# Two-layer transformer with MLA, windowed and neighbourhood attention, SSD, and MLP

A Trainium2 kernel in Tile, and a series of changes to it. Each change is traced through the code, then its result is given.

The kernel runs two layers, each with a modulated norm, an input projection, three attention branches, an SSD branch, an output projection and an MLP. Every `dense` call takes weights split into a high and a low part, forms three matmul products in a `t` bank of PSUM, and lets Scalar or Vector evacuate the bank. Activations live in the 40 `u` slots of `up`; the weights of `dense` pass through the three slots of each of the `wr`, `wh` and `wl` tags; score banks use the four `s` banks. `merge` interleaves branch generators by weighted progress, and `more` feeds the `todo` steps of `mod_sums`, which compute the modulation vectors, between projections. Semaphores and slot waits follow from the traced reads and writes, with the slots of one tag granted in the order of their first writes in the code.

## The inputs

The reference program's inputs, by name, type and shape:

~~~text
x: float32 [1, 512, 1024]
c: float32 [1, 1024]
ctx: float32 [1, 256, 1024]
c_ctx: float32 [1024]
w_mod: float32 [2, 1024, 6144]
b_mod: float32 [2, 6144]
g_norm1: float32 [2, 1024]
w_in: float32 [2, 1024, 2728]
na_rpb: float32 [2, 4, 15, 31]
swa_sink: float32 [2, 4]
mla_g_q: float32 [2, 256]
mla_g_kv: float32 [2, 128]
mla_w_uq: float32 [2, 256, 384]
mla_w_ukv: float32 [2, 128, 512]
ssd_conv_w: float32 [2, 5, 768]
ssd_conv_b: float32 [2, 768]
ssd_dt_bias: float32 [2, 2, 4]
ssd_a_log: float32 [2, 2, 4]
ssd_d: float32 [2, 4]
ssd_g_norm: float32 [2, 256]
w_out: float32 [2, 1024, 1024]
g_norm2: float32 [2, 1024]
w_mlp1: float32 [2, 1024, 4096]
w_mlp2: float32 [2, 4096, 1024]
g_final: float32 [1024]
~~~

## The kernel

This version passes the check below. Parts that the changes do not touch are left out, as marked.

~~~python
from contextlib import ExitStack, nullcontext
import concourse.bass as bass
import concourse.tile as tile
from concourse import mybir
from concourse._compat import with_exitstack
F32 = mybir.dt.float32
F32R = mybir.dt.float32r
I32 = mybir.dt.int32
AF = mybir.ActivationFunctionType
ALU = mybir.AluOpType
AX = mybir.AxisListType
P = 128
KD = 8
SEQ = 512
CTX = 256
T = SEQ + CTX
DEPTH = 2
EPS = 1e-6
BIG = 1e30
GW = 64
GH = 8
IN_BLOCKS = (
    [("xbc", i, 1952 + 128 * i) for i in range(6)]
    + [("z", i, 1696 + 128 * i) for i in range(2)]
    + [("cq", i, 1280 + 128 * i) for i in range(2)]
    + [("ckv", 0, 1536)]
    + [("sq", i, 768 + 128 * i) for i in range(2)]
    + [("sk", 0, 1024)]
    + [("nq", i, 128 * i) for i in range(2)]
    + [("nk", i, 256 + 128 * i) for i in range(2)]
)
BLK = {(g, i): n for n, (g, i, _) in enumerate(IN_BLOCKS)}
NB = 424
VEC = {}
_at = 0
for _n, _w in (("b_mod", 48), ("g1", 8), ("g2", 8), ("gf", 8), ("g_q", 2), ("g_kv", 1), ("conv_b", 6),
               ("conv_w", 30), ("ssd_g", 2), ("d_skip", 2), ("sink", 4), ("a_log", 8), ("dt_bias", 8)):
    VEC[_n] = (_at, _at + _w)
    _at += _w
NVEC = _at
MPROJ = 3
LOWU = (0, 0)
LOWD = (0, 0)
MV = (2, 1)
NU = 40
OS, OM, ON, OD = 0, 2, 4, 6
REUSE = 2
SUMS = 0
CTXQ = 0
AFTER = 1
WARM = 32
NAHEAD = (3, 5)
PACE = (6, 6, 6)
NRM = ((1, 1), (0, 0))
LATE = 0
SSDN = (11, 11)
OUTN = (13, 13)
MLAN = (0, 3)
PROJN = (6, 11)
CONVN = (11, 12)
BACK = (0, 1, 0, 2, 1, 2, 1, 1)
PVM = 1
SLAG = 0
SHARE = ((0.6, 0.8, 0.9), (0.6, 0.7, 0.8))
SR = (1, 1, 1)
QORD = (0, 1, 2)
QF = 1
NQ = 2
ECE = (1,)
WTE = 0
WAE = 0
PN = (1, 3)
RS = (0.723552284, -3.06928058, 2.75650997, -0.653713922, 0.893529892)
CON = {}
# ... lines 75 to 79 left out
NCON = _at
NFIRST = CON["sel"][1]
@with_exitstack
def kernel_body(ctx: ExitStack, tc: tile.TileContext, D: dict, out: bass.AP, dbg=None):
    nc = tc.nc
    V = nc.vector
    A = nc.scalar
    G = nc.gpsimd
    PE = nc.tensor
    counter = [0]
    def nm(s):
        counter[0] += 1
        return f"{s}_{counter[0]}"
    cp = ctx.enter_context(tc.tile_pool(name="cp", bufs=1))
    wp = ctx.enter_context(tc.tile_pool(name="wp", bufs=3))
    up = ctx.enter_context(tc.tile_pool(name="up", bufs=NU))
    kp = ctx.enter_context(tc.tile_pool(name="kp", bufs=1))
    sp = ctx.enter_context(tc.tile_pool(name="sp", bufs=2))
    ps_s = ctx.enter_context(tc.tile_pool(name="ps_s", bufs=4, space=bass.MemoryType.PSUM))
    ps_t = ctx.enter_context(tc.tile_pool(name="ps_t", bufs=4, space=bass.MemoryType.PSUM))
    def unit(tag, name, dtype=F32):
        if tag == "u":
            return up.tile([P, T], dtype, tag="u", name=name)
        return kp.tile([P, 776], dtype, tag=tag, name=name, bufs={"pr": 4, "pT": 3, "q": 4}[tag])
    def pss():
        return ps_s.tile([P, 512], F32, tag="s", name=nm("pS"))
    def pst():
        return ps_t.tile([P, 512], F32, tag="t", name=nm("pt"))
    con = cp.tile([P, NCON], F32, tag="con", name="con")
# ... lines 109 to 111 left out
    ones = cp.tile([P, P], F32, tag="ones", name="ones")
    V.memset(ones, 1.0)
    zero = cp.tile([P, 1], F32, tag="zero", name="zero")
    V.memset(zero, 0.0)
    vecs = []
    for l in range(DEPTH):
        t = cp.tile([P, NVEC], F32, tag=f"vec{l}", name=f"vec{l}")
        G.dma_start(t, D["vec"][l])
        vecs.append({k: t[:, a:b] for k, (a, b) in VEC.items()})
        vecs[l]["conv"] = t[:, VEC["conv_b"][0]:VEC["conv_w"][1]]
    craw = cp.tile([P, KD, 2], F32, tag="craw", name="craw")
    nc.sync.dma_start(craw, D["cT"])
    cact = cp.tile([P, KD, 32], F32, tag="cact", name="cact")
    V.memset(cact, 0.0)
    cth = cp.tile([P, KD, 2], F32, tag="cth", name="cth")
    A.activation(cth, craw, AF.Tanh, scale=0.5)
    V.tensor_scalar(craw, craw, 0.5, None, ALU.mult)
    V.scalar_tensor_tensor(cact[:, :, 0:2], cth, 1.0, craw, ALU.add, ALU.mult)
    mods = [cp.tile([P, 48, 2], F32, tag=f"mod{l}", name=f"mod{l}") for l in range(DEPTH)]
    gsc = [cp.tile([P, 2, KD, 2], F32, tag=f"gsc{l}", name=f"gsc{l}") for l in range(DEPTH)]
    def scales(l, i):
        g = gsc[l][:, i]
        V.tensor_scalar(g, mods[l][:, 8 + 24 * i:16 + 24 * i, :], 1.0, None, ALU.add)
        V.tensor_tensor(g, g, vecs[l][f"g{i + 1}"][:, :, None].to_broadcast([P, KD, 2]), ALU.mult)
    def mod_sums(l, b0=0):
        steps = []
        for at in range(b0, 48, 6):
            nb = min(6, 48 - at)
            box = []
            for k in range(KD):
                def step(at=at, W=nb * P, k=k, box=box):
                    w = (wp.tile([P, T], F32, tag="wr", name=nm("wm")) if l else unit("u", nm("wm")))[:, :W]
                    nc.sync.dma_start(w, D["w_mod"][l, k * P:(k + 1) * P, at * P:at * P + W])
                    if k == 0:
                        box.extend(unit("pT" if l else "u", nm("ma"))[:, :W] for _ in range(2))
                    for i, a in enumerate(box):
                        if k == 0:
                            V.tensor_scalar(a, w, cact[:, k, i:i + 1], None, ALU.mult)
                        else:
                            V.scalar_tensor_tensor(a, w, cact[:, k, i:i + 1], a, ALU.mult, ALU.add)
                    if k == KD - 1:
                        ps, n = pst(), W // 2
                        for g in range(4):
                            PE.matmul(ps[32 * g:32 * g + 32, 0:n], ones[:, 0:32],
                                      box[g // 2][:, (g % 2) * n:(g % 2) * n + n], start=True, stop=True)
                        box[:] = [unit("q", nm("msb"))]
                        A.copy(box[0][:, 0:n], ps[:, 0:n])
                steps.append(step)
            def turned(at=at, nt=nb // 2, box=box):
                pt = pst()
                for t in range(nt):
                    PE.transpose(pt[:, t * P:(t + 1) * P], box[0][:, t * P:(t + 1) * P], ident)
                mv = mods[l][:, at:at + 2 * nt, :]
                src = pt[:, 0:nt * P].rearrange("p (t r x c) -> p x t r c", t=nt, r=2, x=2)[:, :, :, :, 0]
                b = vecs[l]["b_mod"][:, at:at + 2 * nt]
                for x in range(2):
                    V.tensor_tensor(mv[:, nt * x:nt * x + nt, :], src[:, x],
                                    b[:, nt * x:nt * x + nt, None].to_broadcast([P, nt, 2]), ALU.add)
                for i in range(2):
                    if at < 16 + 24 * i <= at + 2 * nt:
                        scales(l, i)
            steps.append(turned)
        return steps
    def split_w(raw, shape, pool, th, tl, bufs=None, low=V):
        kw = {"bufs": bufs} if bufs else {}
        wh = pool.tile(shape, F32R, tag=th, name=nm(th), **kw)
        wl = pool.tile(shape, F32R, tag=tl, name=nm(tl), **kw)
        A.copy(wh, raw)
        low.tensor_tensor(wl, raw, wh.bitcast(F32), ALU.subtract)
        return wh, wl
    def load_w(src, nk, low=V):
        raw = wp.tile([P, nk, P], F32, tag="wr", name=nm("wr"))
        nc.sync.dma_start(raw, src)
        return split_w(raw, [P, nk, P], wp, "wh", "wl", low=low)
    def segs_of(full):
        return [(0, 0, SEQ), (1, SEQ, CTX)] if full else [(0, 0, SEQ)]
    def dense(src, acts, segs, evac, ks=range(KD), w=None, low=V):
        k0, nk = min(ks), max(ks) - min(ks) + 1
        wh, wl = w or load_w(src[:, k0:k0 + nk, :], nk, low)
        for s, c0, n in segs:
            ps = pst()
            mm = [(wh, 0, k) for k in ks] + [(wl, 0, k) for k in ks] + [(wh, 1, k) for k in ks]
            for i, (w, a, k) in enumerate(mm):
                PE.matmul(ps[:, :n], w[:, k - k0, :], acts[k][a][:, c0:c0 + n],
                          start=i == 0, stop=i == len(mm) - 1)
            evac(s, c0, n, ps[:, :n])
        return wh, wl
    def merge(*gens):
        gens = [[g, 0, n] for g, n in gens]
        while gens:
            g = min(gens, key=lambda x: (x[1] + 0.5) / x[2])
            try:
                next(g[0])
                g[1] += 1
            except StopIteration:
                gens.remove(g)
    def rsqrt_small(y, ss, n, tag):
        v = sp.tile([P, n], F32, tag=tag + "v", name=nm("rsv"))
        q = sp.tile([P, n], F32, tag=tag + "q", name=nm("rsq"))
# ... lines 211 to 217 left out
    def rstd_col(sq, width, n_feat, bank=pst):
        nt = width // P
        pst_ = bank()
        for t in range(nt):
            for i, x in enumerate(sq):
                PE.matmul(pst_[:, t:t + 1], x[:, t * P:(t + 1) * P], ones[:, 0:1], start=i == 0,
                          stop=i == len(sq) - 1)
        ss = sp.tile([P, nt], F32, tag=f"ss{nt}", name=nm("ss"))
        V.tensor_scalar(ss, pst_[:, :nt], 1.0 / n_feat, EPS, ALU.mult, ALU.add)
        rs = sp.tile([P, nt], F32, tag=f"rs{nt}", name=nm("rs"))
        rsqrt_small(rs, ss, nt, f"r{nt}")
        return rs
    def bcast(rs, width, bank=pst):
        pb = bank()
        for t in range(width // P):
            PE.transpose(pb[:, t * P:(t + 1) * P], rs[:, t:t + 1].to_broadcast([P, P]), ident)
        return pb
    def norm_seg(h, c0, n, order, acts, gs=None, shift=None, r=0, scale=None, final=None):
        cs = slice(c0, c0 + n)
        sq = []
        for i, d in enumerate(order):
            q = unit("q", nm("sq"))
            A.activation(q[:, :n], h[d][:, cs], AF.Square)
            if scale is not None:
                A.activation(h[d][:, cs], h[d][:, cs], AF.Copy, scale=scale[:, d:d + 1])
            if 0 < i < KD - (LATE if scale is None else 2):
                G.tensor_tensor(sq[0][:, :n], sq[0][:, :n], q[:, :n], ALU.add)
            else:
                sq.append(q)
            yield
        rs = rstd_col(sq, n, 1024)
        yield
        pb = bcast(rs, n)
        yield
        if final is not None:
            for d in order:
                final(d, cs, pb[:, :n])
                yield
            return
        if not acts:
            acts.extend((unit("u", nm("ah"), F32R), unit("u", nm("al"), F32R)) for _ in range(KD))
        for d in range(KD):
            t = unit("pr", nm("xn"))
# ... lines 261 to 270 left out
    def split_o(o, pieces):
        ah, al = unit("u", nm("oh"), F32R), unit("u", nm("ol"), F32R)
        return (ah, al), [lambda cs=slice(c0, c0 + n): (
            A.copy(ah[:, cs], o[:, cs]),
            V.tensor_tensor(al[:, cs], o[:, cs], ah[:, cs].bitcast(F32), ALU.subtract)) for _, c0, n in pieces]
    def split_all(o, pieces):
        parts, steps = split_o(o, pieces)
        for f in steps:
            f()
        return parts
    def dump(name, a):
        if dbg is not None and name in dbg:
            nc.sync.dma_start(dbg[name], a)
    turn = [0.0, 0.74]
    def evac(dst, src):
        turn[0] += turn[1]
        if turn[0] >= 1.0:
            turn[0] -= 1.0
            A.copy(dst, src)
        else:
            V.tensor_copy(dst, src)
    anchors = []
    LAG = 2
    def behind(fn, lag=LAG):
        if len(anchors) >= lag:
            with tc.issue_after(anchors[-lag]):
                fn()
        else:
            fn()
    def attend(q, k, parts, sinks, vt, put, sgn=-1.0, paired=False):
# ... lines 301 to 303 left out
        m2 = sp.tile([P, 2], F32, tag="m2", name=nm("m2"), bufs=4)
        s2 = sp.tile([P, 2], F32, tag="s2", name=nm("s2"), bufs=4)
        def terms(a):
            if not isinstance(q[a], tuple):
                return [(q[a], k[a])]
            return [(q[a][0], k[a][0]), (q[a][1], k[a][0]), (q[a][0], k[a][1])]
        ats = ([], [])
        if paired:
            off, prev = 0, None
            for k0, n, tab in parts:
                if off == 0 or off + n - b0 > 512:
                    banks, b0 = (pss(), pss()), off
                dst = [banks[a][:, off - b0:off - b0 + n] for a in range(2)]
                nmm = len(terms(0))
                for i in range(nmm):
                    for a in range(2):
                        x, y = terms(a)[i]
                        with (tc.issue_after(prev.ins) if prev else nullcontext()):
                            prev = PE.matmul(dst[a], x, y[:, k0:k0 + n], start=i == 0, stop=i == nmm - 1)
                for a in range(2):
                    ats[a].append((dst[a], off, n, tab))
                off += n
        else:
            for a in range(2):
                off = 0
                for k0, n, tab in parts:
                    if off == 0 or off + n - b0 > 512:
                        bank, b0 = pss(), off
                    dst = bank[:, off - b0:off - b0 + n]
                    mm = terms(a)
                    for i, (x, y) in enumerate(mm):
                        PE.matmul(dst, x, y[:, k0:k0 + n], start=i == 0, stop=i == len(mm) - 1)
                    ats[a].append((dst, off, n, tab))
                    off += n
        for a in range(2):
            pr = unit("pr", nm("pr"))
            at = ats[a]
            mcol = m2[:, a:a + 1]
            if tabs:
                first = BIG if sinks is None else sinks[a]
                for i, (ps, o0, n, tab) in enumerate(reversed(at)):
                    V.tensor_tensor_reduce(pr[:, o0:o0 + n], ps,
                                           zero.to_broadcast([P, n]) if tab is None else tab[a], -sgn,
                                           first if i == 0 else m2x, ALU.add, ALU.min,
                                           mcol if i == len(at) - 1 else (m2x := sp.tile([P, 1], F32, tag="m2x", name=nm("mx"), bufs=4)))
                src = pr[:, :off]
            else:
                ps = at[0][0]
                if sgn < 0:
                    V.tensor_reduce(mcol, ps[:, :off], AX.X, ALU.min)
                else:
                    V.tensor_reduce(mcol, ps[:, :off], AX.X, ALU.max, negate=True)
                if sinks is not None:
                    V.tensor_tensor(mcol, mcol, sinks[a], ALU.min)
                src = ps[:, :off]
            A.activation(pr[:, :off], src, AF.Exp, scale=-1.0 if tabs else sgn, bias=mcol, accum_out=s2[:, a:a + 1])
            if sinks is not None:
                e1 = sp.tile([P, 1], F32, tag="e1", name=nm("e1"), bufs=4)
                A.activation(e1, sinks[a], AF.Exp, scale=-1.0, bias=mcol)
                V.tensor_tensor(s2[:, a:a + 1], s2[:, a:a + 1], e1, ALU.add)
            V.reciprocal(s2[:, a:a + 1], s2[:, a:a + 1])
            if NRM[(not tabs) + 0][a]:
                V.tensor_scalar(pr[:, :off], pr[:, :off], s2[:, a:a + 1], None, ALU.mult)
            else:
                A.activation(pr[:, :off], pr[:, :off], AF.Copy, scale=s2[:, a:a + 1])
            probs.append(pr)
        pts = []
        for a in range(2):
            pT = unit("pT", nm("pT"))
            for g0 in range(0, nkt, 4):
                n = min(4, nkt - g0)
                pt = pst()
                for i in range(n):
                    PE.transpose(pt[:, i * P:(i + 1) * P], probs[a][:, (g0 + i) * P:(g0 + i + 1) * P], ident)
                evac(pT[:, g0 * P:(g0 + n) * P], pt[:, :n * P])
            pts.append(pT)
        pv = pt[:, 384:512] if PVM and nkt % 4 else pst()
        for t in range(nkt):
            for a in range(2):
                last_mm = PE.matmul(pv[64 * a:64 * a + 64, :P], vt(a, t), pts[a][:, t * P:(t + 1) * P],
                                    start=t == 0, stop=t == nkt - 1)
        anchors.append(last_mm.ins)
        put(pv[:, :P])
    dp = ctx.enter_context(tc.tile_pool(name="dp", bufs=1, space=bass.MemoryType.DRAM))
    h = []
    for d in range(KD):
        t = unit("u", nm("h"))
        (nc.sync, nc.scalar)[d % 2].dma_start(t[:, :SEQ], D["hT"][d * P:(d + 1) * P, :SEQ])
        h.append(t)
    todo = mod_sums(0, 16)
    def more(n=1):
        for _ in range(n):
            if todo:
                todo.pop(0)()
    hold_src = [D["hT"][d * P:(d + 1) * P, :] for d in range(KD)]
    acts = []
    oscr = [dp.tile([KD, P, 2, KD, P], F32, tag=f"oscr{l}", name=nm("oscr")) for l in range(DEPTH)]
    def split_ahead(l):
        def step(d):
            parts = load_w(D["w_out"][l, d], KD)
            for i, x in enumerate(parts):
                G.dma_start(oscr[l][d, :, i], x.bitcast(F32))
        return [lambda d=d: step(d) for d in range(KD)]
    fetched = [0]
    def fetch_o(l, d, k0, nk):
        fetched[0] += 1
        w = wp.tile([P, 2, nk, P], F32R, tag=("wr", "wh", "wl")[fetched[0] % 3], name=nm("wo"))
        nc.sync.dma_start(w.bitcast(F32), oscr[l][d, :, :, k0:k0 + nk, :])
        return w[:, 0], w[:, 1]
    def first_mod(d):
        ps = pst()
        for k in range(KD):
            if k % 3 == 0:
                w = unit("u", nm("wm"))
                nk = min(3, KD - k)
                nc.sync.dma_start(w[:, :nk * 256], D["w_mod0"][d, :, k:k + nk, :].rearrange("p k c -> p (k c)"))
            g = k % 4
            PE.matmul(ps[32 * g:32 * g + 32, 0:256], cact[:, k, :], w[:, (k % 3) * 256:(k % 3) * 256 + 256],
                      start=k < 4, stop=k >= 4)
        m = unit("q", nm("msb"))
        A.copy(m[:, 0:256], ps[:, 0:256])
        yield
        pt = ps[:, 256:260]
        for i in range(2):
            PE.matmul(pt[:, 2 * i:2 * i + 2], m[:, i * P:(i + 1) * P], cv["sel"], start=True, stop=True)
        mv = mods[0][:, 0:16, :].rearrange("p (i d) r -> p i d r", i=2)[:, :, d, :]
        b = vecs[0]["b_mod"][:, 0:16].rearrange("p (i d) -> p i d", i=2)[:, :, d]
# ... lines 431 to 433 left out
    def first_norm(load_b, lat, ctx_):
        pbs = unit("u", nm("pbs"))
        gs, shift = gsc[0][:, 0], mods[0][:, 0:8, :]
        def squares(c0, n, tag):
            acc, late = None, []
            for d in range(KD):
                q = unit(tag, nm("sq"))
# ... lines 441 to 445 left out
                else:
                    late.append(q)
            return [acc, *late]
        def modulate(d, s, c0, n):
            cs = slice(c0, c0 + n)
            t = unit("pr", nm("xn"))
            V.scalar_tensor_tensor(t[:, :n], h[d][:, cs], gs[:, d, s:s + 1], pbs[:, cs], ALU.mult, ALU.mult)
            A.activation(acts[d][0][:, cs], t[:, :n], AF.Identity, bias=shift[:, d, s:s + 1])
            V.scalar_tensor_tensor(acts[d][1][:, cs], t[:, :n], shift[:, d, s:s + 1],
                                   acts[d][0][:, cs].bitcast(F32), ALU.add, ALU.subtract)
        pw = pst()
        for i in range(WARM):
            PE.matmul(pw[:, :P], ones, ones, start=True, stop=True)
        rs = rstd_col(squares(0, SEQ, "q"), SEQ, 1024)
        fm = [first_mod(d) for d in range(KD)]
        next(fm[0])
        load_b(0)
        pb = bcast(rs, SEQ)
        A.copy(pbs[:, 0:SEQ], pb)
        next(fm[0])
        acts.extend((unit("u", nm("ah"), F32R), unit("u", nm("al"), F32R)) for _ in range(KD))
        modulate(0, 0, 0, SEQ)
        next(fm[1])
        next(fm[1])
        for i in range(KD):
            nc.sync.dma_start(h[i][:, SEQ:T], D["hT"][i * P:(i + 1) * P, SEQ:T])
        modulate(1, 0, 0, SEQ)
        for d in range(KD):
# ... lines 474 to 479 left out
            if d == 4:
                nc.sync.dma_start(con[:, NFIRST:], D["con"][:, NFIRST:])
            if d == CTXQ:
                sq = squares(SEQ, CTX, "pr")
# ... lines 484 to 502 left out
    order.enter_context(tc.manual_schedule(engines={nc.sync.engine, nc.tensor.engine}))
    def transition(block, norm, parts):
        w, before = {}, iter(())
        for pi, part in enumerate(parts):
# ... lines 507 to 519 left out
    for l in range(DEPTH):
# ... lines 521 to 526 left out
        WS = sum(n for _, _, n in segs)
# ... lines 528 to 531 left out
        dk = kp.tile([P, 6, 40], F32, tag="dk", name=nm("dk"), bufs=1)
        def vtok(t, c0, n):
            return vs[0][:, t * P + c0:t * P + c0 + n]
        acc = [pss()[:, :NB] for _ in range(4)]
        slabs = []
        def slab(pc, tiles, kks=range(2)):
            for kk in kks:
                k = 2 * pc + kk
                for t in tiles:
                    for x, (a, w) in enumerate(((0, 0), (0, 1), (1, 0))):
                        PE.matmul(acc[t], acts[k][a][:, t * P:(t + 1) * P], slabs[pc][w][:, kk, :],
                                  start=k == 0 and x == 0, stop=k == KD - 1 and x == 2)
        def load_b(pc):
            raw = wp.tile([P, 2, NB], F32, tag="wr", name=nm("br"))
            nc.sync.dma_start(raw, D["w_b"][l, pc])
            slabs.append(split_w(raw, [P, 2, NB], wp, "wh", "wl"))
        if l == 0:
            def ctx_(k):
                if k == 0:
                    acc.extend(pst()[:, :NB] for _ in range(2))
                slab(k // 2, (4, 5), [k % 2])
# ... lines 553 to 570 left out
        vscr = dp.tile([T, 256], F32, tag=f"vscr{l}", name=nm("vscr"))
# ... lines 572 to 579 left out
        def in_proj(g, i, sg, fn):
            dense(D["w_a"][l, BLK[g, i]], acts, sg, fn)
            more(MPROJ)
        def copy_to(tile_, scale=None, permute=False):
            def fn(s, c0, n, ps):
                dst = tile_[:, c0:c0 + n]
# ... lines 586 to 604 left out
        def proj(g, i):
            if SR[1] and g == "nk":
                blocks[g, i] = unit("u", nm(g), F32R), unit("u", nm(g), F32R)
                in_proj(g, i, full, split_to(*blocks[g, i], 1.0))
                return
            blocks[g, i] = unit("u", nm(g))
            in_proj(g, i, segs if g in ("cq", "sq", "nq") else full,
                    copy_to(blocks[g, i], scale={"sq": -0.125, "nq": 0.125}.get(g), permute=g in ("nq", "nk")))
        def small(name):
            return kp.tile([P, 6, 8], F32, tag=name, name=nm(name))
# ... lines 615 to 617 left out
        def time_steps():
            bias = vec["dt_bias"][:, None, :].to_broadcast([P, 6, 8])
            V.tensor_tensor(v0, dk[:, :, 0:8], bias, ALU.add)
            V.scalar_tensor_tensor(ab, v0, -1.0, v0, ALU.mult, ALU.max)
            A.activation(ab, ab, AF.Exp, scale=-1.0)
            V.tensor_scalar(w0, ab, 2.0, None, ALU.add)
            V.reciprocal(w0, w0)
            V.tensor_tensor(ab, ab, w0, ALU.mult)
            V.tensor_tensor(w0, ab, ab, ALU.mult)
            V.tensor_scalar(w1, w0, 1.0 / 17, None, ALU.mult)
            for c in (15, 13, 11, 9, 7, 5, 3):
                V.scalar_tensor_tensor(w1, w1, 1.0 / c, w0, ALU.add, ALU.mult)
            V.scalar_tensor_tensor(w1, w1, 1.0, ab, ALU.add, ALU.mult)
            V.tensor_scalar(v0, v0, 0.0, None, ALU.max)
            V.scalar_tensor_tensor(dt, w1, 2.0, v0, ALU.mult, ALU.add)
            ea = sp.tile([P, 8], F32, tag="ea", name=nm("ea"))
            A.activation(ea, vec["a_log"], AF.Exp)
            V.scalar_tensor_tensor(dta, dt, -1.0, ea[:, None, :].to_broadcast([P, 6, 8]), ALU.mult, ALU.mult)
            pc = pst()
            for di, tri in enumerate((cv["up"], cv["lo"])):
                PE.matmul(pc[:, 24 * di:24 * di + 24], tri, dta[:, :, 4 * di:4 * di + 4], start=True, stop=True)
            PE.matmul(pc[:, 48:96], ones, dta, start=True, stop=True)
            for di in range(2):
                V.tensor_copy(cumJ[:, :, 4 * di:4 * di + 4], pc[:, 24 * di:24 * di + 24].rearrange("p (t e) -> p t e", e=4))
            V.tensor_copy(tot, pc[:, 48:96].rearrange("p (t e) -> p t e", e=8))
            A.activation(cd, tot, AF.Exp)
            V.tensor_tensor(wdt, tot, cumJ, ALU.subtract)
            A.activation(wdt, wdt, AF.Exp)
            V.tensor_tensor(wdt, wdt, dt, ALU.mult)
        xbcT = {}
        hconv = sp.tile([P, 36], F32, tag="hconv", name=nm("hconv"))
        V.tensor_scalar(hconv, vec["conv"], 0.5, None, ALU.mult)
        def conv(i):
            sg = full if i < 4 else segs
            W = sum(n for _, _, n in sg)
            raw = unit("q", nm("raw"))
            for c0, n in ((0, 2), (514, 4), (774, 2)):
                G.memset(raw[:, c0:c0 + n], 0.0)
            def put(s, c0, n, ps):
                evac(raw[:, 2 + 4 * s + c0:2 + 4 * s + c0 + n], ps)
            in_proj("xbc", i, sg, put)
            wc = hconv[:, 6:36].rearrange("p (k i) -> p k i", i=6)[:, :, i]
            n = W + 4 * (len(sg) - 1)
            acc = unit("q", nm("acc"))
            A.activation(acc[:, :n], raw[:, 0:n], AF.Identity, scale=wc[:, 0:1], bias=hconv[:, i:i + 1])
            for kk in range(1, 5):
                V.scalar_tensor_tensor(acc[:, :n], raw[:, kk:kk + n], wc[:, kk:kk + 1], acc[:, :n],
                                       ALU.mult, ALU.add)
            A.activation(raw[:, :n], acc[:, :n], AF.Tanh)
            xt_ = unit("u", nm("xbcT"))
            for s, c0, m in sg:
                V.scalar_tensor_tensor(xt_[:, c0:c0 + m], raw[:, c0 + 4 * s:c0 + 4 * s + m], 1.0,
                                       acc[:, c0 + 4 * s:c0 + 4 * s + m], ALU.add, ALU.mult)
            xbcT[i] = xt_
        zs = {}
        def gate_z(i):
            z = unit("u", nm("z"))
            th = unit("q", nm("zt"))
            def put(s, c0, n, ps):
                A.activation(th[:, c0:c0 + n], ps, AF.Tanh, scale=0.5)
                A.activation(z[:, c0:c0 + n], ps, AF.Copy, scale=0.5)
            in_proj("z", i, segs, put)
            V.scalar_tensor_tensor(z[:, :WS], th[:, :WS], 1.0, z[:, :WS], ALU.add, ALU.mult)
            zs[i] = z
        def ssd():
# ... lines 683 to 686 left out
            def piece():
                if not box:
                    su = unit("u", nm("st"))
                    box.extend(su[:, 256 * i:256 * i + 256] for i in range(3))
                return box.pop(0)
            def st(t, g, di, e):
                return S[t, g][:, (2 * di + e) * 64:(2 * di + e) * 64 + 64]
# ... lines 694 to 739 left out
            for t in range(WS // P):
                cs = slice(t * P, (t + 1) * P)
                for g in range(2):
                    pc, pb = pss(), pss()
                    BT, CT = xbcT[2 + g], xbcT[4 + g]
# ... lines 745 to 781 left out
                    y = kp.tile([P, P], F32, tag="y", name=nm("y"), bufs=2)
# ... lines 783 to 800 left out
            for g in range(2):
                dump(f"od{l}{g}", zs[g][:, :WS])
        def rows(x, a, cs=slice(0, T)):
            if isinstance(x, tuple):
                return tuple(y[64 * a:64 * a + 64, cs] for y in x)
            return x[64 * a:64 * a + 64, cs]
        def split_q(x, n):
            hi, lo = (sp.tile([P, P], F32R, tag=g, name=nm(g), bufs=NQ) for g in ("nqh", "nql"))
            A.copy(hi[0:n], x)
            G.tensor_tensor(lo[0:n], x, hi[0:n].bitcast(F32), ALU.subtract)
            return hi, lo
        def mla():
# ... lines 813 to 842 left out
            krr = kp.tile([P, 6, 32], F32, tag="krr", name=nm("krr"))
            tk = kp.tile([P, 4, 32], F32, tag="tk", name=nm("tk"))
# ... lines 845 to 855 left out
            def put_k(hd, r0, r1, c0, n, ps):
                if not SR[2]:
                    evac(kh[hd][r0:r1, c0:c0 + n], ps)
                    return
                hi, lo = (x[r0:r1, c0:c0 + n] for x in kh[hd])
                A.copy(hi, ps)
                V.tensor_tensor(lo, ps, hi.bitcast(F32), ALU.subtract)
# ... lines 863 to 916 left out
                    def vt(a, t, b=b, j=j):
                        t, hd = t if j < 4 else 4 + t, 2 * b + a
                        return vm[t // 3][:, (t % 3) * 256 + hd * 64:(t % 3) * 256 + hd * 64 + 64]
# ... lines 920 to 931 left out
        def swa_rope():
            cos, sin = unit("u", nm("cos")), unit("u", nm("sin"))
            G.dma_start(cos[:, :SEQ], D["rope_s"][:, 0])
            G.dma_start(sin[:, :SEQ], D["rope_s"][:, 1])
            for key in (("sq", 0), ("sq", 1), ("sk", 0)):
                x = blocks[key]
                pp = pst()
                PE.matmul(pp, cv["perm_s"], x[:, :SEQ], start=True, stop=True)
                t = unit("q", nm("rt"))
                V.tensor_tensor(t[:, :SEQ], pp, sin[:, :SEQ], ALU.mult)
                V.tensor_tensor(x[:, :SEQ], x[:, :SEQ], cos[:, :SEQ], ALU.mult)
                V.tensor_tensor(x[:, :SEQ], x[:, :SEQ], t[:, :SEQ], ALU.add)
                if SR[0] and key[0] == "sk":
                    blocks[key] = split_all(x, full)
                yield
        def swa():
            nsink = sp.tile([P, 4], F32, tag="nsink", name=nm("nsink"))
            V.tensor_scalar(nsink, vec["sink"], -1.0, None, ALU.mult)
            for b in range(2):
                os_ = unit("u", nm("os"))
                for j in range(WS // P):
                    cs = slice(j * P, (j + 1) * P)
                    lo_, hi_ = max(j - 1, 0), min(j + 1, 3)
                    nb = (hi_ - lo_ + 1) * P
                    if j < 4:
                        m0 = (lo_ - (j - 1)) * P
                        tab = cv["band"][:, m0:m0 + nb]
                        part = [(lo_ * P, nb, [tab, tab]), (SEQ, CTX, None)]
                        tiles = list(range(lo_, hi_ + 1)) + [4, 5]
                    else:
                        part, tiles = [(SEQ, CTX, None)], [4, 5]
                    def vt(a, t, tiles=tiles):
                        return vtok(tiles[t], 64 * a, 64)
                    x = blocks["sq", b][:, cs]
                    if SR[0]:
                        x = split_q(x, P)
                    attend([rows(x, a, slice(0, P)) for a in range(2)], [rows(blocks["sk", 0], a) for a in range(2)], part,
                           [nsink[:, hd:hd + 1] for hd in (b, b + 2)], vt,
                           lambda ps, os_=os_, cs=cs: evac(os_[:, cs], ps), paired=True)
                    yield
                dump(f"ob{l}{b}", os_[:, :WS])
                oacts[OS + b] = split_all(os_, segs)
        vnu = []
        def vnap(j, c0, n):
            if not vnu:
                vnu.extend(unit("u", nm("vnap")) for _ in range(3))
                cols = vscr[0:SEQ, :].rearrange("(r c) f -> c r f", c=GW)
                for i, c0_ in enumerate((0, 16, 32, 48, 8, 24, 40)):
                    G.dma_start(vnap(i, 0, 256), cols[c0_:c0_ + 16])
                for i in range(2):
                    G.dma_start(vnap(7 + i, 0, 256), vscr[SEQ + i * P:SEQ + (i + 1) * P, :])
            return vnu[j // 3][:, (j % 3) * 256 + c0:(j % 3) * 256 + c0 + n]
        tabs = {}
        def na_tables(b):
            for i in range(2):
                tt = unit("u", nm("tab"))
                nc.sync.dma_start(tt, D["na_tab"][l, b, :, i * T:(i + 1) * T])
                tabs[b, i] = tt
                yield
        def na():
            for b in range(2):
                on = unit("u", nm("on"))
                for j in range(WS // P):
                    cs = slice(j * P, (j + 1) * P)
                    if j < 4:
                        tt = [2 * (1, 0, 0, 2)[j] + a for a in range(2)]
# ... lines 998 to 1002 left out
                    def vt(a, t, b=b, tiles=tiles):
                        c0 = (2 * b + a) * 64
                        return vnap(tiles[t], c0, 64)
# ... lines 1006 to 1008 left out
                    def put(ps, on=on, j=j, cs=cs):
                        if j < 4:
                            dst = on[:, 0:SEQ].rearrange("p (r c) -> p c r", c=GW)[:, 16 * j:16 * j + 16, :]
                            evac(dst, ps.rearrange("p (c r) -> p c r", r=GH))
                        else:
                            evac(on[:, cs], ps)
                    attend([rows(x, a, slice(0, P)) for a in range(2)], [rows(blocks["nk", b], a) for a in range(2)], part, None, vt, put, sgn=1.0, paired=True)
                    if j == 3:
                        oacts[ON + b], steps = split_o(on, segs)
                    if j in (3, 5):
                        steps.pop(0)()
                    yield
                dump(f"oa{l}{b}", on[:, :WS])
        def calls(*fns):
            for f in fns:
                behind(f)
                yield
        KA, KB = (0, 1, 2, 3), (4, 5, 6, 7)
        h = [None] * KD
        hold = hold_src
        def out_block(d, part, s, c0, n, ks, w=None):
            if h[d] is None:
                h[d] = unit("u", nm("h"))
            src = h[d][:, c0:c0 + n]
            if part == 0:
                old = unit("pT", nm("old"))
                nc.sync.dma_start(old[:, :n], hold[d][:, c0:c0 + n])
                src = old[:, :n]
            def add(s, c0, n, ps):
                V.scalar_tensor_tensor(h[d][:, c0:c0 + n], ps, mod[:, 16 + d, s:s + 1], src, ALU.mult, ALU.add)
            return dense(None, oacts, [(s, c0, n)], add, ks, w or fetch_o(l, d, min(ks), len(ks)))
        def pj(*keys):
            return [lambda k=k: proj(*k) for k in keys]
        na_ = 2 * WS // P
        turn[1] = SHARE[l][0]
        latent = mla()
        ahead = split_ahead(0) if l == 0 else []
        def some():
            for _ in range(2):
                if ahead:
                    ahead.pop(0)()
        proj("ckv", 0)
        some()
        proj("cq", 0)
        some()
        next(latent)
        proj("cq", 1)
        some()
        next(latent)
        next(latent)
        time_steps()
        proj("sq", 0)
        some()
        next(latent)
        rope = [lambda: next(roped) for _ in range(3)]
        roped = swa_rope()
        merge((latent, MLAN[l] + na_),
              (calls(*pj(("sq", 1), ("sk", 0)), *rope, *pj(("nq", 0), ("nk", 0), ("nq", 1), ("nk", 1))), PROJN[l]))
        turn[1] = SHARE[l][1]
        merge((swa(), na_),
              (calls(*[lambda i=i: conv(i) for i in range(6)], lambda: gate_z(0), lambda: gate_z(1)), CONVN[l]))
        more(len(todo))
        for b in range(2):
            for _ in na_tables(b):
                pass
        vnap(0, 0, 64)
        turn[1] = SHARE[l][2]
        outa = [lambda d=d, p=p: out_block(d, 0, *p, KA) for p in parts for d in range(KD)]
        merge((ssd(), SSDN[l] + na_), (na(), na_), (calls(*outa), OUTN[l]))
        nacts = []
        def norm2(s, c0, n, order):
            return norm_seg(h, c0, n, order, nacts, gsc[l][:, 1], mod[:, 24:32, :], s)
        rest = transition(lambda d, p, w: out_block(d, 1, *p, KB, w), norm2, fine)
        if not last:
            hscr = dp.tile([KD * P, SEQ], F32, tag="hscr", name=nm("hscr"))
            hold_src = [hscr[d * P:(d + 1) * P, :] for d in range(KD)]
        def up_block(qd, f, sg, out=None, w=None):
            hh, hl = out or (unit("u", nm("hh"), F32R), unit("pT" if f == KD - 1 else "u", nm("hl"), F32R))
            def act(s, c0, n, ps):
                r, r2 = unit("q", nm("r")), unit("pr", nm("r2"))
                A.activation(r[:, :n], ps, AF.Relu)
                A.activation(hh[:, c0:c0 + n], r[:, :n], AF.Square)
                V.tensor_tensor(r2[:, :n], r[:, :n], r[:, :n], ALU.mult)
                V.tensor_tensor(hl[:, c0:c0 + n], r2[:, :n], hh[:, c0:c0 + n].bitcast(F32), ALU.subtract)
            w = dense(D["w_mlp1"][l, qd * KD + f], nacts, sg, act, w=w, low=(V, G)[LOWU[l]])
            return (hh, hl), w
        def down_block(qd, d, hid, sg, w=None):
            def add(s, c0, n, ps):
                V.scalar_tensor_tensor(h[d][:, c0:c0 + n], ps, mod[:, 40 + d, s:s + 1], h[d][:, c0:c0 + n],
                                       ALU.mult, ALU.add)
            w = dense(D["w_mlp2"][l, qd, d], hid, sg, add, w=w, low=(V, G)[LOWD[l]])
            if qd == 3 and not last and sg[0][0] == 0:
                cs = slice(sg[0][1], sg[0][1] + sg[0][2])
                nc.scalar.dma_start(hold_src[d][:, cs], h[d][:, cs])
            return w
        if not last:
            sums, ahead = mod_sums(l + 1), split_ahead(l + 1)
            for i in range(0, len(sums), 9):
                todo.extend(sums[i:i + 9])
                todo.append(ahead.pop(0))
        for qd in range(4):
            hid = []
            if qd == 0:
                ahead = []
                for f in range(NAHEAD[l]):
                    ahead.append(up_block(qd, f, parts[:1]))
                    for _ in range(PACE[l]):
                        next(rest, None)
                for _ in rest:
                    pass
                for f, (o, w) in enumerate(ahead):
                    hid.append(up_block(qd, f, parts[1:], o, w if len(ahead) < 3 else None)[0])
            while len(hid) < KD:
                hid.append(up_block(qd, len(hid), segs)[0])
                more(MV[0])
            if qd < 3:
                for d in range(KD):
                    down_block(qd, d, hid, segs)
                    more(MV[1])
        more(len(todo))
        acts = []
        if last:
            def final(d, cs, pb):
                V.tensor_tensor(h[d][:, cs], h[d][:, cs], pb, ALU.mult)
                (nc.sync, nc.scalar)[d % 2].dma_start(out[d * P:(d + 1) * P, cs], h[d][:, cs])
            def norm1(s, c0, n, order):
                return norm_seg(h, c0, n, order, None, scale=vec["gf"], final=final)
        else:
            def norm1(s, c0, n, order):
                return norm_seg(h, c0, n, order, acts, gsc[l + 1][:, 0], mods[l + 1][:, 0:8, :], s)
        rest = transition(lambda d, p, w: down_block(3, d, hid, [p], w), norm1, fine)
    for _ in rest:
        pass
def _layout(inp):
# ... lines 1143 to 1146 left out
    D = {}
# ... lines 1148 to 1156 left out
    for n, i, c0 in IN_BLOCKS:
        cols.append(sq[128 * i:128 * i + 128] if n == "sq" else np.arange(c0, c0 + 128))
    wa = w_in[:, :, np.concatenate(cols)].reshape(DEPTH, KD, P, len(IN_BLOCKS), P)
    D["w_a"] = c_(wa.transpose(0, 3, 2, 1, 4))
    bc = np.concatenate([np.arange(512, 768), np.arange(1152, 1280), np.arange(2720, 2728), np.arange(1664, 1696)])
# ... lines 1162 to 1169 left out
    rows = np.concatenate([np.arange(256 + 64 * h, 256 + 64 * h + 64) for h in (0, 2, 1, 3)] +
                          [np.arange(512, 768), np.arange(0, 256), np.arange(768, 1024)])
    wo = g["w_out"][:, rows, :].reshape(DEPTH, KD, P, KD, P)
    D["w_out"] = c_(wo.transpose(0, 3, 2, 1, 4))
    D["w_mlp1"] = c_(g["w_mlp1"].reshape(DEPTH, KD, P, 32, P).transpose(0, 3, 2, 1, 4))
    D["w_mlp2"] = c_(g["w_mlp2"].reshape(DEPTH, 4, KD, P, KD, P).transpose(0, 1, 4, 3, 2, 5))
    vec = np.zeros((DEPTH, P, NVEC), f)
    def put(l, name, a):
        lo, hi = VEC[name]
        vec[l, :, lo:hi] = a
# ... lines 1180 to 1195 left out
    def cput(name, a):
        lo, hi = CON[name]
        con[:, lo:hi] = a
# ... lines 1199 to 1219 left out
    D["rope_s"] = c_(np.stack([np.tile(c, (2, 1)), np.tile(s, (2, 1))], axis=1))
    c, s = rope(32)
    D["rope_m"] = c_(np.stack([np.tile(c, (4, 1)), np.tile(s, (4, 1))], axis=1))
# ... lines 1223 to 1237 left out
def kernel(**inputs):
# ... lines 1239 to 1244 left out
    D = {k: nc.dram_tensor(f"in_{k}_dram", a.shape, F32, kind="ExternalInput").ap() for k, a in arrays.items()}
    out = nc.dram_tensor("out_0_dram", (1024, SEQ), F32, kind="ExternalOutput").ap()
# ... lines 1247 to 1251 left out
~~~

## The check

Each version is built for the chip and then run in the instruction-level simulator with its race detector on. The run must end, and the outputs must be finite and agree with the reference within bounds. A version can fail by a data race (a PSUM bank conflict among them), a semaphore race, a deadlock, NaN or inf, wrong values, a read of memory that it has not written, or a refusal by the build. The simulator fills memory that was never written with NaN and refuses most reads of bytes that still belong to an earlier tile. Tile gives a tile its slot at its first write; tiles of one tag take their slots in the order in which the code first writes them, while other ready work may be reordered; a deadlock over slots is found when the kernel is built.

## Change 1, to the kernel above

~~~diff
--- before.py
+++ after.py
@@ -39,6 +39,7 @@
     _at += _w
 NVEC = _at
 MPROJ = 3
+MLAG = (10, 1)
 LOWU = (0, 0)
 LOWD = (0, 0)
 MV = (2, 1)
@@ -138,8 +139,9 @@
         for at in range(b0, 48, 6):
             nb = min(6, 48 - at)
             box = []
+            W = nb * P
             for k in range(KD):
-                def step(at=at, W=nb * P, k=k, box=box):
+                def step(at=at, W=W, k=k, box=box):
                     w = (wp.tile([P, T], F32, tag="wr", name=nm("wm")) if l else unit("u", nm("wm")))[:, :W]
                     nc.sync.dma_start(w, D["w_mod"][l, k * P:(k + 1) * P, at * P:at * P + W])
                     if k == 0:
@@ -149,14 +151,14 @@
                             V.tensor_scalar(a, w, cact[:, k, i:i + 1], None, ALU.mult)
                         else:
                             V.scalar_tensor_tensor(a, w, cact[:, k, i:i + 1], a, ALU.mult, ALU.add)
-                    if k == KD - 1:
-                        ps, n = pst(), W // 2
-                        for g in range(4):
-                            PE.matmul(ps[32 * g:32 * g + 32, 0:n], ones[:, 0:32],
-                                      box[g // 2][:, (g % 2) * n:(g % 2) * n + n], start=True, stop=True)
-                        box[:] = [unit("q", nm("msb"))]
-                        A.copy(box[0][:, 0:n], ps[:, 0:n])
-                steps.append(step)
+                steps.append((len(steps), step))
+            def total(W=W, box=box):
+                ps, n = pst(), W // 2
+                for g in range(4):
+                    PE.matmul(ps[32 * g:32 * g + 32, 0:n], ones[:, 0:32],
+                              box[g // 2][:, (g % 2) * n:(g % 2) * n + n], start=True, stop=True)
+                box[:] = [unit("q", nm("msb"))]
+                A.copy(box[0][:, 0:n], ps[:, 0:n])
             def turned(at=at, nt=nb // 2, box=box):
                 pt = pst()
                 for t in range(nt):
@@ -170,8 +172,10 @@
                 for i in range(2):
                     if at < 16 + 24 * i <= at + 2 * nt:
                         scales(l, i)
-            steps.append(turned)
-        return steps
+            late = MLAG[l]
+            steps.append((len(steps) + late, total))
+            steps.append((len(steps) + late + 3, turned))
+        return [f for _, f in sorted(steps, key=lambda x: x[0])]
     def split_w(raw, shape, pool, th, tl, bufs=None, low=V):
         kw = {"bufs": bufs} if bufs else {}
         wh = pool.tile(shape, F32R, tag=th, name=nm(th), **kw)
@@ -399,11 +403,28 @@
     acts = []
     oscr = [dp.tile([KD, P, 2, KD, P], F32, tag=f"oscr{l}", name=nm("oscr")) for l in range(DEPTH)]
     def split_ahead(l):
-        def step(d):
-            parts = load_w(D["w_out"][l, d], KD)
-            for i, x in enumerate(parts):
-                G.dma_start(oscr[l][d, :, i], x.bitcast(F32))
-        return [lambda d=d: step(d) for d in range(KD)]
+        if l:
+            def block(d):
+                for i, x in enumerate(load_w(D["w_out"][l, d], KD)):
+                    G.dma_start(oscr[l][d, :, i], x.bitcast(F32))
+            return [lambda d=d: block(d) for d in range(KD)]
+        due = []
+        def spill():
+            if due:
+                d, ks, parts = due.pop()
+                for i, x in enumerate(parts):
+                    G.dma_start(oscr[l][d, :, i, ks], x.bitcast(F32))
+        def half(d, ks):
+            spill()
+            if d > 1 and not ks.start:
+                more()
+            raw, wh, wl = (unit("u", nm(n), t)[:, 0:512].rearrange("p (k c) -> p k c", c=P)
+                           for n, t in (("or", F32), ("oh", F32R), ("ol", F32R)))
+            nc.sync.dma_start(raw, D["w_out"][l, d, :, ks])
+            A.copy(wh, raw)
+            V.tensor_tensor(wl, raw, wh.bitcast(F32), ALU.subtract)
+            due.append((d, ks, (wh, wl)))
+        return [lambda d=d, k=k: half(d, slice(k, k + 4)) for d in range(KD) for k in (0, 4)] + [spill]
     fetched = [0]
     def fetch_o(l, d, k0, nk):
         fetched[0] += 1
@@ -1042,23 +1063,14 @@
         na_ = 2 * WS // P
         turn[1] = SHARE[l][0]
         latent = mla()
-        ahead = split_ahead(0) if l == 0 else []
-        def some():
-            for _ in range(2):
-                if ahead:
-                    ahead.pop(0)()
         proj("ckv", 0)
-        some()
         proj("cq", 0)
-        some()
         next(latent)
         proj("cq", 1)
-        some()
         next(latent)
         next(latent)
         time_steps()
         proj("sq", 0)
-        some()
         next(latent)
         rope = [lambda: next(roped) for _ in range(3)]
         roped = swa_rope()
@@ -1066,7 +1078,8 @@
               (calls(*pj(("sq", 1), ("sk", 0)), *rope, *pj(("nq", 0), ("nk", 0), ("nq", 1), ("nk", 1))), PROJN[l]))
         turn[1] = SHARE[l][1]
         merge((swa(), na_),
-              (calls(*[lambda i=i: conv(i) for i in range(6)], lambda: gate_z(0), lambda: gate_z(1)), CONVN[l]))
+              (calls(*[lambda i=i: conv(i) for i in range(6)], lambda: gate_z(0), lambda: gate_z(1)), CONVN[l]),
+              (calls(*(split_ahead(0) if l == 0 else [])), 17))
         more(len(todo))
         for b in range(2):
             for _ in na_tables(b):
@@ -1103,9 +1116,11 @@
             return w
         if not last:
             sums, ahead = mod_sums(l + 1), split_ahead(l + 1)
-            for i in range(0, len(sums), 9):
-                todo.extend(sums[i:i + 9])
-                todo.append(ahead.pop(0))
+            for i, f in enumerate(sums):
+                todo.append(f)
+                if i % 8 == 7 and ahead:
+                    todo.append(ahead.pop(0))
+            todo.extend(ahead)
         for qd in range(4):
             hid = []
             if qd == 0:
~~~

The change splits the matmuls of `mod_sums` into a delayed `total` step, and moves the layer-0 `split_ahead` into the `swa` merge as half blocks in `u` tiles with a deferred `spill`. Two things are to be checked: whether the 40 `u` slots cover `or`, `oh`, `ol` and the longer-held `box` sums, and whether `msb` leaves enough `q` slots for `conv` until `turned` reads it.

With `late` 10, block i takes keys 10i to 10i+7 and its `total` key 10i+18. Ten projections use 30 steps; six `conv` calls and the first halves of `d` 2, 3 and 4 reach step 51. Block 5's `box` opens at step 48, while block 4's `total` is step 57, in `gate_z(1)`'s `more`. Holders are then `acts` 16, `xbcT` 6, two boxes 4, `nk` 4, `nq` 2, `oacts[OM]` and `oacts[OM + 1]` 4, `vs[0]`, `os_`: 38. `or`, `oh`, `ol` make 41 for 40 `u` slots.

In `q`, `msb`, `raw` and `acc` take three of four slots.

`acts` and both boxes wait for `gate_z(1)`'s matmuls, which need a `t` bank. Two banks hold `pv` of `b` 1, `j` 0 and 1, for the second `os_`; two hold `gate_z(0)`'s segments for `z`. Those tiles and the first `os_`'s split follow `ol` in the `u` order; the other holders are read later still. `ol` waits for `gate_z(1)`, its bank for `os_` or `z`, and these for `ol`.

Verdict: it deadlocks.

Result: the version deadlocked.

~~~text
DeadlockException: Deadlock detected!
Tile pt_812_3733 (needed by I-3734, InstMatmult from kernel.py::199) is waiting for a slot of tag 't' of pool 'ps_t' (bufs=4); all of that tag's slots are held by pt_766_3539, pt_775_3565, pt_776_3592, pt_803_3703.
Tile pr_873_3991 (needed by I-3994, InstActivation from kernel.py::363) is waiting for a slot of tag 'pr' of pool 'kp' (bufs=4); all of that tag's slots are held by pr_826_3827, pr_829_3837, pr_849_3913, pr_852_3923.
Tile pS_909_4109 (needed by I-4110, InstMatmult from kernel.py::719) is waiting for a slot of tag 's' of pool 'ps_s' (bufs=4); all of that tag's slots are held by pS_871_3983, pS_872_3984, pS_888_4038, pS_889_4039.
[cut]
~~~

## Change 2, to the kernel above

~~~diff
--- before.py
+++ after.py
@@ -39,6 +39,7 @@
     _at += _w
 NVEC = _at
 MPROJ = 3
+MLAG = (7, 1)
 LOWU = (0, 0)
 LOWD = (0, 0)
 MV = (2, 1)
@@ -138,8 +139,9 @@
         for at in range(b0, 48, 6):
             nb = min(6, 48 - at)
             box = []
+            W = nb * P
             for k in range(KD):
-                def step(at=at, W=nb * P, k=k, box=box):
+                def step(at=at, W=W, k=k, box=box):
                     w = (wp.tile([P, T], F32, tag="wr", name=nm("wm")) if l else unit("u", nm("wm")))[:, :W]
                     nc.sync.dma_start(w, D["w_mod"][l, k * P:(k + 1) * P, at * P:at * P + W])
                     if k == 0:
@@ -149,14 +151,14 @@
                             V.tensor_scalar(a, w, cact[:, k, i:i + 1], None, ALU.mult)
                         else:
                             V.scalar_tensor_tensor(a, w, cact[:, k, i:i + 1], a, ALU.mult, ALU.add)
-                    if k == KD - 1:
-                        ps, n = pst(), W // 2
-                        for g in range(4):
-                            PE.matmul(ps[32 * g:32 * g + 32, 0:n], ones[:, 0:32],
-                                      box[g // 2][:, (g % 2) * n:(g % 2) * n + n], start=True, stop=True)
-                        box[:] = [unit("q", nm("msb"))]
-                        A.copy(box[0][:, 0:n], ps[:, 0:n])
-                steps.append(step)
+                steps.append((len(steps), step))
+            def total(W=W, box=box):
+                ps, n = pst(), W // 2
+                for g in range(4):
+                    PE.matmul(ps[32 * g:32 * g + 32, 0:n], ones[:, 0:32],
+                              box[g // 2][:, (g % 2) * n:(g % 2) * n + n], start=True, stop=True)
+                box[:] = [unit("q" if l else "u", nm("msb"))]
+                A.copy(box[0][:, 0:n], ps[:, 0:n])
             def turned(at=at, nt=nb // 2, box=box):
                 pt = pst()
                 for t in range(nt):
@@ -170,8 +172,10 @@
                 for i in range(2):
                     if at < 16 + 24 * i <= at + 2 * nt:
                         scales(l, i)
-            steps.append(turned)
-        return steps
+            late = MLAG[l]
+            steps.append((len(steps) + late, total))
+            steps.append((len(steps) + late + 3, turned))
+        return [f for _, f in sorted(steps, key=lambda x: x[0])]
     def split_w(raw, shape, pool, th, tl, bufs=None, low=V):
         kw = {"bufs": bufs} if bufs else {}
         wh = pool.tile(shape, F32R, tag=th, name=nm(th), **kw)
@@ -1042,23 +1046,14 @@
         na_ = 2 * WS // P
         turn[1] = SHARE[l][0]
         latent = mla()
-        ahead = split_ahead(0) if l == 0 else []
-        def some():
-            for _ in range(2):
-                if ahead:
-                    ahead.pop(0)()
         proj("ckv", 0)
-        some()
         proj("cq", 0)
-        some()
         next(latent)
         proj("cq", 1)
-        some()
         next(latent)
         next(latent)
         time_steps()
         proj("sq", 0)
-        some()
         next(latent)
         rope = [lambda: next(roped) for _ in range(3)]
         roped = swa_rope()
@@ -1066,7 +1061,8 @@
               (calls(*pj(("sq", 1), ("sk", 0)), *rope, *pj(("nq", 0), ("nk", 0), ("nq", 1), ("nk", 1))), PROJN[l]))
         turn[1] = SHARE[l][1]
         merge((swa(), na_),
-              (calls(*[lambda i=i: conv(i) for i in range(6)], lambda: gate_z(0), lambda: gate_z(1)), CONVN[l]))
+              (calls(*[lambda i=i: conv(i) for i in range(6)], lambda: gate_z(0), lambda: gate_z(1)), CONVN[l]),
+              (calls(*(split_ahead(0) if l == 0 else [])), 17))
         more(len(todo))
         for b in range(2):
             for _ in na_tables(b):
@@ -1103,9 +1099,11 @@
             return w
         if not last:
             sums, ahead = mod_sums(l + 1), split_ahead(l + 1)
-            for i in range(0, len(sums), 9):
-                todo.extend(sums[i:i + 9])
-                todo.append(ahead.pop(0))
+            for i, f in enumerate(sums):
+                todo.append(f)
+                if i % 8 == 7 and ahead:
+                    todo.append(ahead.pop(0))
+            todo.extend(ahead)
         for qd in range(4):
             hid = []
             if qd == 0:
~~~

The change delays the matmuls of `mod_sums` into a `total` step, puts the layer-0 `msb` in `u`, and runs the layer-0 `split_ahead` beside `swa` and `conv`. Two things are to be checked: whether the `u` slots cover `msb` and the `box` sums held until `total`, and whether the `wr`, `wh` and `wl` slots shared by `split_ahead` and `dense` are always released.

With `late` 7, block i's `total` has key 10i+15. At step 43, in `conv(4)`, `u` holds `acts` 16, two boxes 4, `sq` 2, `sk` 2, `nk` 4, `nq` 2, `oacts[OM]` and `oacts[OM + 1]` 4, `vs[0]`, `os_`, `xbcT` 4: all 40, so the step's `wm` waits. Step 44 is block 3's `total`: its matmuls need only a `t` bank and return two slots; `msb` keeps one until step 48.

When the first `os_` is split, 36 must stay, with six `xbcT` and one box. Beside `pv` of `b` 1, `j` 0 and `gate_z(0)`'s segments, one `t` bank passes `j` 1's transposes, so the remaining scores fit `pr` and `s`, and `sq` and `sk` leave. Two parts, the second `os_` and `z` make 39 once the first `os_` goes. The banks drain, and `gate_z(1)`'s matmuls release `acts` for block 5's `box`.

`wr` is read by `A.copy` and Vector steps, `wh` by the Vector subtraction, `wh` and `wl` by matmuls or `G.dma_start`, and `fetch_o`'s tiles in all three by matmuls. No such reader needs a later load's weight tile, so the three slots per tag close no cycle by themselves.

Verdict: it passes the check.

Result: the version passed the check.

## Change 3, on top of change 2

~~~diff
--- before.py
+++ after.py
@@ -157,7 +157,7 @@
                 for g in range(4):
                     PE.matmul(ps[32 * g:32 * g + 32, 0:n], ones[:, 0:32],
                               box[g // 2][:, (g % 2) * n:(g % 2) * n + n], start=True, stop=True)
-                box[:] = [unit("q" if l else "u", nm("msb"))]
+                box[:] = [unit("q", nm("msb"))]
                 A.copy(box[0][:, 0:n], ps[:, 0:n])
             def turned(at=at, nt=nb // 2, box=box):
                 pt = pst()
@@ -403,11 +403,28 @@
     acts = []
     oscr = [dp.tile([KD, P, 2, KD, P], F32, tag=f"oscr{l}", name=nm("oscr")) for l in range(DEPTH)]
     def split_ahead(l):
-        def step(d):
-            parts = load_w(D["w_out"][l, d], KD)
-            for i, x in enumerate(parts):
-                G.dma_start(oscr[l][d, :, i], x.bitcast(F32))
-        return [lambda d=d: step(d) for d in range(KD)]
+        if l:
+            def block(d):
+                for i, x in enumerate(load_w(D["w_out"][l, d], KD)):
+                    G.dma_start(oscr[l][d, :, i], x.bitcast(F32))
+            return [lambda d=d: block(d) for d in range(KD)]
+        due = []
+        def spill():
+            if due:
+                d, ks, parts = due.pop()
+                for i, x in enumerate(parts):
+                    G.dma_start(oscr[l][d, :, i, ks], x.bitcast(F32))
+        def half(d, ks):
+            spill()
+            if d > 1 and not ks.start:
+                more()
+            raw, wh, wl = (unit("u", nm(n), t)[:, 0:512].rearrange("p (k c) -> p k c", c=P)
+                           for n, t in (("or", F32), ("oh", F32R), ("ol", F32R)))
+            nc.sync.dma_start(raw, D["w_out"][l, d, :, ks])
+            A.copy(wh, raw)
+            V.tensor_tensor(wl, raw, wh.bitcast(F32), ALU.subtract)
+            due.append((d, ks, (wh, wl)))
+        return [lambda d=d, k=k: half(d, slice(k, k + 4)) for d in range(KD) for k in (0, 4)] + [spill]
     fetched = [0]
     def fetch_o(l, d, k0, nk):
         fetched[0] += 1
@@ -1046,10 +1063,18 @@
         na_ = 2 * WS // P
         turn[1] = SHARE[l][0]
         latent = mla()
+        ahead = split_ahead(0) if l == 0 else []
+        def some():
+            for _ in range(2):
+                if ahead:
+                    ahead.pop(0)()
         proj("ckv", 0)
+        some()
         proj("cq", 0)
+        some()
         next(latent)
         proj("cq", 1)
+        some()
         next(latent)
         next(latent)
         time_steps()
~~~

The change returns `msb` to `q`, makes the layer-0 `split_ahead` work in half blocks on `u` tiles with a deferred `spill`, and restores the early `some` calls beside the merged stream. Two things are to be checked: whether `u` has free slots for `or`, `oh` and `ol` at both call sites, and whether both lists together leave every half of `oscr[0]` correctly written before `fetch_o` reads it.

The early `some` calls run six halves before `nq`, `nk`, `os_` or any `xbcT` exists. One calls `more`, so 31 steps precede the merge and the first half of `d` 4 runs step 52. There `acts` 16, `xbcT` 6, two boxes 4, `nk` 4, `nq` 2, `oacts[OM]` and `oacts[OM + 1]` 4, `vs[0]` and `os_` make 38 of 40, beside what `sq` and `sk` still hold. Block 4's `total` is step 54, in `gate_z(0)`'s `more`. Beside `pv` of `b` 1, `j` 0 and `gate_z(0)`'s two segments, `total` takes the fourth `t` bank, copies into `msb` in `q`, and returns the bank and two slots. With `or`, `oh`, `ol` the sum is 39. That bank then serves `j` 1's transposes, so `sq` and `sk` leave. Once the second `os_` has a slot, `gate_z(1)` gets two banks and frees `acts`.

The early list leaves its sixth half in `due`. The merge's list has its own `due`: 16 halves and a last `spill` write every part of `oscr[0]`, with equal values where repeated. `fetch_o` is traced afterwards and waits on those writes.

Verdict: it passes the check.

Result: the version passed the check.

## Change 4, on top of change 3

~~~diff
--- before.py
+++ after.py
@@ -157,7 +157,7 @@
                 for g in range(4):
                     PE.matmul(ps[32 * g:32 * g + 32, 0:n], ones[:, 0:32],
                               box[g // 2][:, (g % 2) * n:(g % 2) * n + n], start=True, stop=True)
-                box[:] = [unit("q", nm("msb"))]
+                box[:] = [unit("q" if l else "u", nm("msb"))]
                 A.copy(box[0][:, 0:n], ps[:, 0:n])
             def turned(at=at, nt=nb // 2, box=box):
                 pt = pst()
@@ -1063,18 +1063,10 @@
         na_ = 2 * WS // P
         turn[1] = SHARE[l][0]
         latent = mla()
-        ahead = split_ahead(0) if l == 0 else []
-        def some():
-            for _ in range(2):
-                if ahead:
-                    ahead.pop(0)()
         proj("ckv", 0)
-        some()
         proj("cq", 0)
-        some()
         next(latent)
         proj("cq", 1)
-        some()
         next(latent)
         next(latent)
         time_steps()
~~~

The change puts the layer-0 `msb` in `u` instead of `q` and removes the early `some` calls, leaving `split_ahead(0)` only in the `swa` merge. Two things are to be checked: whether the `u` slots cover `msb`, the `box` sums and the `or`, `oh`, `ol` tiles during that merge, and whether the final `spill` completes `oscr[0]` before `fetch_o` reads it.

With `late` 7, block 5's `box` opens at step 49, in `conv(5)`, and block 4's `total` is step 54, in `gate_z(0)`'s `more`. When `d` 4's first half, at step 51, wants `ol`, the 40 `u` slots hold `acts` 16, `xbcT` 6, block 5's box 2, `nk` 4, `nq` 2, `oacts[OM]` and `oacts[OM + 1]` 4, `sk`'s parts 2, `vs[0]`, `os_`, `or` and `oh`: 40. Block 4's box has left through `total`'s matmuls.

The last `spill` is the seventeenth call and empties `due` ahead of `fetch_o` in the code.

The four `t` banks hold `pv` of `b` 1, `j` 0, for the second `os_`; `gate_z(0)`'s two segments, for `z`; and `total`'s `ps`, for `msb`. All three targets are `u` tiles behind `ol`. So `gate_z(1)` gets no bank and `acts` stay. The transposes of `j` 1 get none either: `pr` stays filled by `j` 1 and 2, the `s` banks by `j` 3 and 4, and `j` 5 never reads `sk`. `ol` waits for those slots, and they wait for `ol`.

Verdict: it deadlocks.

Result: the version deadlocked.

~~~text
DeadlockException: Deadlock detected!
Tile pt_800_3690 (needed by I-3691, InstMatmult from kernel.py::381) is waiting for a slot of tag 't' of pool 'ps_t' (bufs=4); all of that tag's slots are held by pt_766_3539, pt_775_3565, pt_776_3592, pt_779_3627.
Tile pr_849_3913 (needed by I-3915, InstCustomDveAnt from kernel.py::349) is waiting for a slot of tag 'pr' of pool 'kp' (bufs=4); all of that tag's slots are held by pr_793_3669, pr_796_3679, pr_826_3827, pr_829_3837.
Tile pS_888_4038 (needed by I-4040, InstMatmult from kernel.py::326) is waiting for a slot of tag 's' of pool 'ps_s' (bufs=4); all of that tag's slots are held by pS_847_3899, pS_848_3900, pS_871_3983, pS_872_3984.
[cut]
~~~

## Change 5, on top of change 3

~~~diff
--- before.py
+++ after.py
@@ -39,7 +39,7 @@
     _at += _w
 NVEC = _at
 MPROJ = 3
-MLAG = (7, 1)
+MLAG = (10, 1)
 LOWU = (0, 0)
 LOWD = (0, 0)
 MV = (2, 1)
@@ -157,7 +157,7 @@
                 for g in range(4):
                     PE.matmul(ps[32 * g:32 * g + 32, 0:n], ones[:, 0:32],
                               box[g // 2][:, (g % 2) * n:(g % 2) * n + n], start=True, stop=True)
-                box[:] = [unit("q", nm("msb"))]
+                box[:] = [unit("q" if l else "u", nm("msb"))]
                 A.copy(box[0][:, 0:n], ps[:, 0:n])
             def turned(at=at, nt=nb // 2, box=box):
                 pt = pst()
@@ -416,7 +416,7 @@
                     G.dma_start(oscr[l][d, :, i, ks], x.bitcast(F32))
         def half(d, ks):
             spill()
-            if d > 1 and not ks.start:
+            if False:
                 more()
             raw, wh, wl = (unit("u", nm(n), t)[:, 0:512].rearrange("p (k c) -> p k c", c=P)
                            for n, t in (("or", F32), ("oh", F32R), ("ol", F32R)))
@@ -1063,18 +1063,10 @@
         na_ = 2 * WS // P
         turn[1] = SHARE[l][0]
         latent = mla()
-        ahead = split_ahead(0) if l == 0 else []
-        def some():
-            for _ in range(2):
-                if ahead:
-                    ahead.pop(0)()
         proj("ckv", 0)
-        some()
         proj("cq", 0)
-        some()
         next(latent)
         proj("cq", 1)
-        some()
         next(latent)
         next(latent)
         time_steps()
~~~

The change raises the layer-0 `MLAG` to 10, puts the layer-0 `msb` in `u`, disables `more` inside `half`, and removes the early `some` calls. Two things are to be checked: whether the `u` slots cover two blocks of `box` sums with `msb`, `or`, `oh` and `ol`, and whether `more(len(todo))` finishes the remaining `total` and `turned` steps before `out_block` reads `mod`.

With `late` 10, block 5's `box` opens at step 48 and block 4's `total` is step 57 of 60. Ten projections use 30 steps and six `conv` calls 18; `half` now uses none. When `d` 4's first half follows `conv(5)`, `u` must keep `acts` 16, `xbcT` 6, two boxes 4, `nk` 4, `nq` 2, `oacts[OM]` and `oacts[OM + 1]` 4, `vs[0]` and `os_`: 38. `or`, `oh`, `ol` make 41 for 40 slots, even after step 50 has released block 3's `msb`.

Both `gate_z` calls use steps 49 to 54; `more(len(todo))` runs 55 to 60 ahead of `out_block` in the code, so `mod` is ordered.

`acts` leave with `gate_z(1)`'s matmuls, which need a `t` bank; step 57's bank comes behind theirs. Two banks hold `pv` of `b` 1, `j` 0 and 1, for the second `os_`, and two hold `gate_z(0)`'s segments for `z`. Both tiles, and the split of the first `os_`, follow `ol` in the `u` order. `ol` waits for `gate_z(1)`, its bank for `os_` or `z`, and these for `ol`.

Verdict: it deadlocks.

Result: the version deadlocked.

~~~text
DeadlockException: Deadlock detected!
Tile pt_808_3717 (needed by I-3718, InstMatmult from kernel.py::199) is waiting for a slot of tag 't' of pool 'ps_t' (bufs=4); all of that tag's slots are held by pt_763_3523, pt_772_3549, pt_773_3576, pt_799_3687.
Tile pS_909_4109 (needed by I-4110, InstMatmult from kernel.py::719) is waiting for a slot of tag 's' of pool 'ps_s' (bufs=4); all of that tag's slots are held by pS_863_3951, pS_864_3952, pS_880_4006, pS_881_4007.
Tile pr_865_3959 (needed by I-3962, InstActivation from kernel.py::363) is waiting for a slot of tag 'pr' of pool 'kp' (bufs=4); all of that tag's slots are held by pr_821_3806, pr_824_3816, pr_842_3885, pr_845_3895.
[cut]
~~~
